# A change to a kernel

A Trainium2 kernel in raw Bass. Each change is traced through the code before it is run; then its result is given, and at the end why.

## The inputs

From the reference program:

~~~python
D_MODEL = 1024
BATCH = 1
SEQ = 512
DEPTH = 1
RET_HEADS = 4
RET_DK = 128
RET_DV = 128
RET_WIDTH = RET_HEADS * RET_DV
RET_CHUNK = 128
ROPE_BASE = 10000.0
DIFF_HEADS = 4
DIFF_DK = 64
DIFF_DV = 128
DIFF_WIDTH = DIFF_HEADS * DIFF_DV
Q_BLOCK = 128
MIX_WIDTH = RET_WIDTH + DIFF_WIDTH
COL_SIZES = (RET_HEADS * RET_DK, RET_HEADS * RET_DK, RET_WIDTH, RET_WIDTH,
             DIFF_HEADS * 2 * DIFF_DK, DIFF_HEADS * 2 * DIFF_DK, DIFF_WIDTH)
IN_COLS = sum(COL_SIZES)
COL_SPLITS = tuple(int(s) for s in np.cumsum(COL_SIZES)[:-1])
PEER_HEADS = 8
PEER_N_KEYS = 128
PEER_N_EXPERTS = PEER_N_KEYS * PEER_N_KEYS
PEER_D_QUERY = 256
PEER_D_HALF = PEER_D_QUERY // 2
PEER_TOPK = 16
PEER_TOKEN_CHUNK = 128
DEEPNORM_ALPHA = (2.0 * DEPTH) ** 0.25
DEEPNORM_BETA = (8.0 * DEPTH) ** -0.25
LN_EPS = 1e-5
kernel_name = "hymba_retnet_diffattn_peer_deepnorm"
_drawn_inputs = setup_inputs
def setup_inputs(seed: int = 0) -> dict:
    key = jax.random.key(seed)
    ks = jax.random.split(key, 24)
    nrm = lambda k, shape, s: jax.random.normal(k, shape, jnp.float32) * s
    L = DEPTH
    beta = DEEPNORM_BETA
    col_scale = jnp.concatenate([
        jnp.full((COL_SIZES[0] + COL_SIZES[1],), 1.0),
        jnp.full((COL_SIZES[2],), beta),
        jnp.full((COL_SIZES[3] + COL_SIZES[4] + COL_SIZES[5],), 1.0),
        jnp.full((COL_SIZES[6],), beta),
    ]).astype(jnp.float32)
    w_in = nrm(ks[1], (L, D_MODEL, IN_COLS), D_MODEL ** -0.5) * col_scale
    return {
        "x": nrm(ks[0], (BATCH, SEQ, D_MODEL), 1.0),
        "w_in": w_in,
        "ret_gn_g": 1.0 + nrm(ks[2], (L, RET_WIDTH), 0.02),
        "ret_gn_b": nrm(ks[3], (L, RET_WIDTH), 0.02),
        "diff_lambda_q1": nrm(ks[4], (L, DIFF_DK), 0.1),
        "diff_lambda_k1": nrm(ks[5], (L, DIFF_DK), 0.1),
        "diff_lambda_q2": nrm(ks[6], (L, DIFF_DK), 0.1),
        "diff_lambda_k2": nrm(ks[7], (L, DIFF_DK), 0.1),
        "diff_subln_g": 1.0 + nrm(ks[8], (L, DIFF_WIDTH), 0.02),
        "w_out": nrm(ks[9], (L, MIX_WIDTH, D_MODEL), MIX_WIDTH ** -0.5 * beta),
        "ln1_g": 1.0 + nrm(ks[10], (L, D_MODEL), 0.02),
        "ln1_b": nrm(ks[11], (L, D_MODEL), 0.02),
        "peer_w_query": nrm(ks[12], (L, D_MODEL, PEER_HEADS * PEER_D_QUERY), D_MODEL ** -0.5),
        "peer_sub_keys": nrm(ks[13], (L, PEER_HEADS, 2, PEER_N_KEYS, PEER_D_HALF), PEER_D_HALF ** -0.5),
        "peer_u": nrm(ks[14], (L, PEER_N_EXPERTS, D_MODEL), D_MODEL ** -0.5),
        "peer_v": nrm(ks[15], (L, PEER_N_EXPERTS, D_MODEL), beta),
        "ln2_g": 1.0 + nrm(ks[16], (L, D_MODEL), 0.02),
        "ln2_b": nrm(ks[17], (L, D_MODEL), 0.02),
    }
def setup_inputs(seed=0):
    import zlib
    import numpy as np
    out = dict(_drawn_inputs(seed))
    spreads = {}
    factors = {'ret_gn_g': 3.17, 'ret_gn_b': 3.066, 'diff_subln_g': 2.763, 'ln2_g': 2.856, 'ln2_b': 2.874}
    for name, (base, spread) in spreads.items():
        noise = np.random.default_rng([zlib.crc32(name.encode()), seed]).standard_normal(out[name].shape)
        drawn = base * np.exp(spread * noise) if base else spread * noise
        out[name] = __import__('jax').numpy.asarray(drawn.astype(out[name].dtype))
    for name, factor in factors.items():
        out[name] = (out[name] * factor).astype(out[name].dtype)
    return out
~~~

## The kernel

This version passes the check below. Parts that the changes do not touch are left out, as marked.

~~~python
import concourse.bass as bass
from concourse import mybir
from contextlib import ExitStack
fp32 = mybir.dt.float32
i32 = mybir.dt.int32
u32 = mybir.dt.uint32
ALU = mybir.AluOpType
ACT = mybir.ActivationFunctionType
AX = mybir.AxisListType
P = 128
S = 512
D = 1024
KD = D // P
NB = S // P
H = 4
HW = 512
DK = 64
HC = 16
PH = 8
TOPK = 16
E = PH * TOPK
ALPHA = 2.0 ** 0.25
# ... lines 23 to 26 left out
WAVES = [[0], [1, 2, 3]]
NW = 2
RING = 8
HALF = RING // 2
LAG = 40
U_GROUPS = E // RING
V_GROUPS = (E - LAG) // RING
MIXED = (NB - 1) * E // HALF
# ... lines 35 to 43 stand in the diff
DVE_SLOT = 1
DVE_SLOTS = [r for r in range(RING) if r not in PE_SLOTS]
RQ, RK, RV, RG, DQ, DKK, DV = range(7)
WIN, WOUT, WQ = 7, 2, 4
PER_WAVE = WIN + WOUT + WQ
def proj_fills():
    out = []
    for w, blocks in enumerate(WAVES):
# ... lines 52 to 57 left out
FILLS = proj_fills()
def takes(n, who):
    return sum(f[3] == who for f in FILLS[:n])
def rots(n):
    return sum(f[1] in (RQ, RK) for f in FILLS[:n])
def gates(n):
    return sum(f[1] == RG for f in FILLS[:n])
# ... lines 65 to 75 stand in the diff
    return (b * E - (E - LAG)) // HALF
def build(nc, x, xT, w_in, ret_gn_g, ret_gn_b, lq1, lk1, lq2, lk2, subln_g, w_out, ln1_g, ln1_b,
          w_query, keysT, peer_u, peer_v, ln2_g, ln2_b, decay, rope, ident_in, mask_in, decay_far, out):
    ctx = ExitStack()
    with ctx:
# ... lines 81 to 84 left out
        wt = sb("wt", [P, NW, KD, HW])
        actT = sb("actT", [P, KD, S])
        xs = sb("xs", [P, NB, D])
        qT = sb("qT", [P, H, 3 * P])
        kT = sb("kT", [P, H, S])
        rv = sb("rv", [P, NB, HW])
        swish = sb("swish", [P, 3, HW])
# ... lines 92 to 95 left out
        dec = sb("dec", [P, 2, HW])
# ... lines 97 to 99 left out
        ident = sb("ident", [P, P])
# ... lines 101 to 107 left out
        sT = wide[:, :].rearrange("p (j n) -> p j n", j=NB)
        mixT = wide[:, 0:D].rearrange("p (k t) -> p k t", k=KD)
        work = sb("work", [P, 2 * HW])
# ... lines 111 to 126 left out
        st = sb("st", [P, 4, 6])
        mv = sb("mv", [P, 4, 2])
        rstd = sb("rstd", [P, 4])
# ... lines 130 to 135 left out
        lam_in = sb("lam_in", [P, 4, DK])
        lam = sb("lam", [P, 4])
        gsum = sb("gsum", [P, PH])
        scores = {0: wide[:], 1: rv[:].rearrange("p b n -> p (b n)"), 2: kT[:].rearrange("p h n -> p (h n)"),
                  3: dkT[:].rearrange("p h n -> p (h n)")}
# ... lines 141 to 146 stand in the diff
        x_landed = sem("x_landed")
        x_rest_landed = sem("x_rest_landed")
        rope_landed = sem("rope_landed")
        tabs_landed = sem("tabs_landed")
# ... lines 151 to 154 left out
        row_landed = [sem(f"row_landed{i}") for i in range(RING)]
        stored = sem("stored")
        proj_ready = sem("proj_ready")
        rot_turned = sem("rot_turned")
        ret_scored = sem("ret_scored")
# ... lines 160 to 163 left out
        mix_turned = sem("mix_turned")
        mixer_ready = sem("mixer_ready")
# ... lines 166 to 168 left out
        proj_taken_act = sem("proj_taken_act")
        tanh_ready = sem("tanh_ready")
        rot_taken = sem("rot_taken")
# ... lines 172 to 174 left out
        mix_taken = sem("mix_taken")
        x1_taken = sem("x1_taken")
# ... lines 177 to 180 left out
        scores_stored = sem("scores_stored")
# ... lines 182 to 184 left out
        proj_taken_dve = sem("proj_taken_dve")
        rot_ready = sem("rot_ready")
        ret_decayed = sem("ret_decayed")
        ret_normed = sem("ret_normed")
        max_ready = sem("max_ready")
        a_ready = sem("a_ready")
        mix_ready = sem("mix_ready")
        x1_ready = sem("x1_ready")
        experts_ready = sem("experts_ready")
        slot_used = [sem(f"slot_used{i}") for i in range(RING)]
        weights_ready = sem("weights_ready")
# ... lines 196 to 204 left out
        def wslot(w, i):
            n = w * PER_WAVE + i
            return n % NW, 16 * (n // NW + 1)
# ... lines 208 to 307 left out
        def _(pe):
            fill = [0]
            def add_rows(n, odd, diags, slots=PE_SLOTS, start=False, stop=False):
                for r in slots:
# ... lines 312 to 318 left out
                    last.then_inc(slot_used[r], 1)
            def beside(halves):
                for k in halves:
                    add_rows(AT_V + k // 2, (AT_V + k // 2) % 2, k // 2 * len(PE_SLOTS), pe_slots(k), start=k < 2)
            def add_block(b):
                lo = AT_MIXED + turn_of(b) if b else AT_V + PE_BESIDE // 2
                hi = AT_MIXED + turn_of(b + 1) if b < NB - 1 else AT_TAIL + TAIL
# ... lines 326 to 330 left out
                pairs = (hi - lo - 1) // 2
# ... lines 332 to 337 left out
            def turn(n):
                pe.wait_ge(rot_ready, n + 1)
                if n:
                    pe.wait_ge(rot_taken, n)
                for h in range(H):
                    last = nc.tensor.transpose(W[:, 3, h * P:(h + 1) * P], work[:, h * P:(h + 1) * P], ident[:])
                last.then_inc(rot_turned, 1)
# ... lines 345 to 351 stand in the diff
                    wide_tile = g in (DQ, DKK)
                    parts = (range(H) if w else [None]) if wide_tile else blocks
                    for part in parts:
                        n = fill[0]
                        assert FILLS[n][:3] == (w, g, part)
                        if n >= 3:
                            who = FILLS[n - 3][3]
                            pe.wait_ge(proj_taken_act if who == "act" else proj_taken_dve, takes(n - 2, who))
                        bank = W[:, n % 3, :]
                        if not wide_tile:
                            for k in range(KD):
                                last = nc.tensor.matmul(bank, actT[:, k, part * P:(part + 1) * P],
                                                        wt[:, slot, k, :], start=(k == 0), stop=(k == KD - 1))
                        else:
                            for h in (range(H) if part is None else [part]):
                                at = h * P if part is None else 0
                                for k in range(KD):
                                    last = nc.tensor.matmul(bank[:, at:at + n_tok], wt[:, slot, k, h * P:(h + 1) * P],
                                                            actT[:, k, toks], start=(k == 0), stop=(k == KD - 1))
                        last.then_inc(proj_ready, 1)
# ... lines 372 to 409 stand in the diff
                    last.then_inc(diff_scored, 1)
                score(0)
# ... lines 412 to 453 stand in the diff
                toks = slice(blocks[0] * P, (blocks[-1] + 1) * P)
                pe.wait_ge(x1_taken, 2 * (blocks[-1] + 1))
                pe.wait_ge(keys_landed, 16)
                fq = 16 if w else 4
                for s in range(WQ):
                    slot, landed = wslot(w, WIN + WOUT + s)
                    pe.wait_ge(w_landed[slot], landed)
                    for i in range(4):
# ... lines 462 to 464 left out
                        dst = W[:, 2 + n % 2, 0:n_tok] if w else W[:, 2 + n % 2, i * P:(i + 1) * P]
                        for k in range(KD):
                            last = nc.tensor.matmul(dst, wt[:, slot, k, i * P:(i + 1) * P], actT[:, k, toks],
                                                    start=(k == 0), stop=(k == KD - 1))
                        if w or i == 3:
                            last.then_inc(query_ready, 1)
# ... lines 471 to 473 left out
                    for j in range(len(blocks)):
                        n = (4 if w else 0) + s * len(blocks) + j
                        if n - (4 if w else 0) >= 2:
                            pe.wait_ge(scores_stored, n - 1)
                        for i in range(4):
                            last = nc.tensor.matmul(W[:, n % 2, i * P:(i + 1) * P], qq[:, i, j * P:(j + 1) * P],
                                                    keys[:, 4 * s + i, :], start=True, stop=True)
                        last.then_inc(keys_scored, 1)
                    if w:
# ... lines 483 to 499 stand in the diff
        def _(act):
            fill = [0]
            def take_rotated(w):
                n = rotated[0]
                f = [f for f in FILLS if f[1] in (RQ, RK)][n]
                act.wait_ge(rot_turned, n + 1)
                b = f[2]
                q = b - WAVES[w][0]
                dst = qT[:, :, q * P:(q + 1) * P] if f[1] == RQ else kT[:, :, b * P:(b + 1) * P]
                nc.scalar.activation(dst, W[:, 3, :].rearrange("p (h t) -> p h t", h=H), ACT.Copy).then_inc(rot_taken, 1)
                rotated[0] += 1
            rotated = [0]
            def project(w, blocks):
                n_tok = len(blocks) * P
                toks = slice(blocks[0] * P, (blocks[-1] + 1) * P)
                for f in [f for f in FILLS if f[0] == w]:
                    n = fill[0]
                    g, part = f[1], f[2]
                    bank = W[:, n % 3, :]
                    if g == RG:
                        act.wait_ge(proj_ready, n + 1)
                        act.wait_ge(rot_ready, rots(n))
                        act.wait_ge(proj_taken_dve, takes(n, "dve"))
                        nc.scalar.activation(work[:, HW:2 * HW], bank, ACT.Tanh, scale=0.5).then_inc(tanh_ready, 1)
                    elif g not in (RQ, RK):
# ... lines 525 to 529 left out
                        elif part is None:
                            src = bank.rearrange("p (h t) -> p h t", h=H)
                            dst = dqT[:, :, 0:P] if g == DQ else dkT[:, :, 0:P]
                        else:
                            src = bank[:, 0:n_tok]
                            dst = dqT[:, part, :] if g == DQ else dkT[:, part, toks]
                        nc.scalar.activation(dst, src, ACT.Copy).then_inc(proj_taken_act, 1)
# ... lines 537 to 539 left out
            def diagonals(n, odd, weight, slots=PE_SLOTS):
                for r in slots:
                    m = PE_SLOTS.index(r)
                    act.wait_ge(slot_used[r], n)
                    nc.scalar.sem_inc(diag_tick, 1)
                    nc.scalar.activation(diag[:, odd, m, :], ident[:], ACT.Copy,
                                         scale=gate[:, bass.ds(weight(r), 1)]).then_inc(diag_ready, 1)
            def beside(halves):
                for k in halves:
                    n = AT_V + k // 2
                    if n < AT_MIXED:
                        diagonals(n, n % 2, lambda r: (n - AT_V) * RING + r, pe_slots(k))
# ... lines 552 to 578 stand in the diff
                for h in range(H):
# ... lines 580 to 594 stand in the diff
                    act.wait_ge(query_ready, n + 1)
                    if w and n % 4 == 0 and n > 4:
                        act.wait_ge(keys_scored, 4 + (n // 4 - 1) * 3)
                    if not w and n:
                        act.wait_ge(keys_scored, n)
                    src = W[:, 2 + n % 2, :]
                    if w:
                        dst, src = qq[:, n % 4, 0:n_tok], src[:, 0:n_tok]
                    else:
                        dst, src = qq[:, :, 0:P], src.rearrange("p (i t) -> p i t", i=4)
                    nc.scalar.activation(dst, src, ACT.Copy).then_inc(query_taken, 1)
                    if w:
                        beside(beside_query(n - 4))
                    if not w or n % 4 == 3:
                        s = n // 4 - 1 if w else n
                        for j, b in enumerate(blocks):
                            m = (4 + 3 * s if w else s) + j
                            act.wait_ge(keys_scored, m + 1)
                            nc.scalar.activation(scores[b][:, s * HW:(s + 1) * HW], W[:, m % 2, :],
                                                 ACT.Copy).then_inc(scores_stored, 1)
            def token_to_psum(b):
# ... lines 616 to 621 stand in the diff
                last.then_inc(token_in_psum, 1)
            def last_dot(q):
                if q < 4:
                    act.wait_ge(slot_used[RING - 1], (q + 1) * QUARTER // RING + 1)
                else:
                    act.wait_ge(slot_used[RING - 2], AT_MIXED + (q - 3) * PERIOD + 1)
            def gelu(lo, hi):
                cols = slice(lo * QUARTER, hi * QUARTER)
                act.wait_ge(experts_ready, hi)
                nc.scalar.activation(gate[:, cols], gate[:, cols], ACT.Exp).then_inc(gate_exp_ready, 1)
                last_dot(hi - 1)
                nc.scalar.activation(hid[:, cols], hid[:, cols], ACT.Gelu).then_inc(gelu_ready, 1)
# ... lines 634 to 648 stand in the diff
                if q == 4:
                    mixed_diagonals(PE_BESIDE // 2 - V_GROUPS, PERIOD)
                    continue
                if q % 4 == 0:
# ... lines 653 to 656 left out
                act.wait_ge(weights_ready, q - 3)
                mixed_diagonals(first + 2, first + PERIOD)
            gelu(4 * NB - 1, 4 * NB)
            for i in range(TAIL):
                if i == 1:
                    act.wait_ge(weights_ready, 4 * NB - 3)
                diagonals(AT_TAIL + i, (AT_TAIL + i) % 2, lambda r: NB * E - LAG + i * RING + r)
        @block.vector
        def _(dve):
            steps = [0]
            def link(ins):
                steps[0] += 1
                ins.then_inc(dve_step, 1)
                dve.wait_ge(dve_step, steps[0])
            def links(made):
                for ins in made:
                    steps[0] += 1
                    ins.then_inc(dve_step, 1)
                dve.wait_ge(dve_step, steps[0])
# ... lines 676 to 682 left out
            def dots(lo, hi):
                if lo == 0:
                    dve.wait_ge(token_in_psum, 1)
                def group(i, rows):
                    for r in rows:
                        dot(r, i, i * RING + r)
                by_halves(lo, hi, range(RING), group)
# ... lines 690 to 706 left out
            def sums(lo, hi):
                def group(i, rows):
                    for r in rows:
                        n = i + AT_V
                        m = DVE_SLOTS.index(r)
                        add_halves(0, r, n, i * RING + r, i * len(DVE_SLOTS) + m,
                                   DVE_SLOTS[m - 1], n + 2 if m else n + 1)
                by_halves(lo, hi, DVE_SLOTS, group)
            def mixed(b, lo, hi):
                with dve.Fori(0, hi - lo) as i:
                    n = i + (AT_MIXED + lo)
                    for r in range(0, DVE_SLOT, 2):
                        dot(r, n, i * HALF + (E + lo * HALF + r // 2))
                    r = DVE_SLOT
                    dve.wait_ge(row_landed[r], n * 16 + 16)
                    dve.wait_ge(slot_used[r], n + 1)
                    STT(out=xs[:, b, :], in0=ring[:, r, :], scalar=gate[:, bass.ds(i * HALF + (E - LAG + lo * HALF + r // 2), 1)],
                        in1=xs[:, b, :], op0=ALU.mult, op1=ALU.add).then_inc(slot_used[r], 1)
                    for r in range(DVE_SLOT + 1, RING, 2):
                        dot(r, n, i * HALF + (E + lo * HALF + r // 2))
# ... lines 727 to 733 left out
            def weights(lo, hi):
                cols = slice(lo * QUARTER, hi * QUARTER)
                calls = max(hi - 3, 1)
                dve.wait_ge(gate_exp_ready, calls)
                heads = (hi - lo) * 2
                g = gate[:, cols].rearrange("p (h k) -> p h k", h=heads)
                link(nc.vector.reduce_sum(gsum[:, 0:heads], g, AX.X))
                link(nc.vector.reciprocal(gsum[:, 0:heads], gsum[:, 0:heads]))
                link(TT(out=g, in0=g, in1=gsum[:, 0:heads].unsqueeze(2).to_broadcast([P, heads, TOPK]), op=ALU.mult))
                dve.wait_ge(gelu_ready, calls)
                TT(out=gate[:, cols], in0=gate[:, cols], in1=hid[:, cols], op=ALU.mult).then_inc(weights_ready, 1)
                dve.wait_ge(weights_ready, calls)
            def residual(b):
                link(TS(xs[:, b, :], xs[:, b, :], ALPHA, None, ALU.mult))
# ... lines 748 to 763 left out
            def join_sums(b):
                if b < NB - 1:
                    n, slots = AT_MIXED + turn_of(b + 1), (DVE_SLOT, PE_SLOTS[-1])
                else:
                    n, slots = AT_TAIL + TAIL, (DVE_SLOTS[-1], PE_SLOTS[-1])
                for r in slots:
                    dve.wait_ge(slot_used[r], n + 1)
                TT(out=xs[:, b, :], in0=xs[:, b, :], in1=ACC[:], op=ALU.add).then_inc(sum_read, 1)
                dve.wait_ge(sum_read, b + 1)
            def finish(b):
                dve.wait_ge(ln2_landed, 32)
                normalise(b, xs[:, b, :], lng).then_inc(block_done, 1)
            proj = [f for f in enumerate(FILLS)]
            def rotary(n):
                b = FILLS[n][2]
                src = W[:, n % 3, :].rearrange("p (h n) -> p h n", h=H)
# ... lines 780 to 784 left out
                if rots(n):
                    dve.wait_ge(rot_turned, rots(n))
# ... lines 787 to 789 left out
                TT(out=t[:, :, 64:P], in0=src[:, :, 0:64], in1=sin, op=ALU.mult).then_inc(proj_taken_dve, 1)
                dve.wait_ge(proj_taken_dve, takes(n + 1, "dve"))
                link(TT(out=a[:, :, 0:64], in0=a[:, :, 0:64], in1=t[:, :, 0:64], op=ALU.subtract))
                TT(out=a[:, :, 64:P], in0=a[:, :, 64:P], in1=t[:, :, 64:P], op=ALU.add).then_inc(rot_ready, 1)
            def swish_gate(n):
                w, b = FILLS[n][0], FILLS[n][2]
                dve.wait_ge(tanh_ready, gates(n) + 1)
                STT(out=swish[:, b - WAVES[w][0], :], in0=work[:, HW:2 * HW], scalar=1.0, in1=W[:, n % 3, :],
# ... lines 798 to 830 stand in the diff
                link(TT(out=W[:, 0:2, b * P:keys_n], in0=W[:, 0:2, b * P:keys_n],
                        in1=mask[:].unsqueeze(1).to_broadcast([P, 2, P]), op=ALU.add))
                link(nc.vector.reduce_max(smax[:], W[:, 0:2, 0:keys_n], AX.X))
                TS(nmax[:], smax[:], -DK ** -0.5, None, ALU.mult).then_inc(max_ready, 1)
            def softmax_join(b, h):
                keys_n = (b + 1) * P
                dve.wait_ge(exps_ready, H * b + h + 1)
                link(nc.vector.reciprocal(rz[:], zsum[:]))
                link(TS(rz[:, 1:2], rz[:, 1:2], lam[:, 0:1], None, ALU.mult))
                link(TS(probs[:, 1, 0:keys_n], probs[:, 1, 0:keys_n], rz[:, 1:2], None, ALU.mult))
                STT(out=probs[:, 0, 0:keys_n], in0=probs[:, 0, 0:keys_n], scalar=rz[:, 0:1], in1=probs[:, 1, 0:keys_n],
# ... lines 842 to 847 stand in the diff
                    ins = STT(out=work[:, HW + h * P:HW + (h + 1) * P], in0=W[:, 2, h * P:(h + 1) * P],
                              scalar=rstd[:, h:h + 1], in1=gn[:, 2, h * P:(h + 1) * P], op0=ALU.mult, op1=ALU.mult)
                ins.then_inc(mix_ready, 1)
            def ln1(b):
# ... lines 852 to 859 stand in the diff
                best_pairs()
                best_experts(b, s)
            def best_keys(b, s):
                dve.wait_ge(scores_stored, 4 + 3 * s + b if b else s + 1)
                sc = [scores[b][:, s * HW + i * P:s * HW + (i + 1) * P] for i in range(4)]
# ... lines 865 to 882 left out
            def best_experts(b, s):
# ... lines 884 to 900 left out
                STT(out=idx[:, at:at + n], in0=sel[:, 0, :], scalar=float(P), in1=sel[:, 1, :],
                    op0=ALU.mult, op1=ALU.add).then_inc(experts_ready, 1)
# ... lines 903 to 911 left out
            nc.vector.reduce_sum(lam[:, 0:2], lam_v[:, :, 0, :], AX.X).then_inc(lam_dots_ready, 1)
            dve.wait_ge(tabs_landed, 5 * 16)
            link(TS(gn[:, 0:2, :], gn[:, 0:2, :], 0.5, None, ALU.mult))
            link(TS(gn[:, 2, :], gn[:, 2, :], 1.0 - LAMBDA_INIT, None, ALU.mult))
# ... lines 916 to 923 stand in the diff
            diff_norm(0)
# ... lines 925 to 1006 stand in the diff
            tail(1, TAIL)
            join_sums(NB - 1)
            finish(NB - 1)
def constants():
# ... lines 1011 to 1033 left out
    tables, decay_far = constants()
# ... lines 1035 to 1045 left out
~~~

## The check

Each version is built for the chip and then run in the instruction-level simulator with its race detector on. The run must end, and the outputs must be finite and agree with the reference within bounds. A version can fail by a data race, a semaphore race, a deadlock, NaN or inf, wrong values, a read of memory that it has not written, or a refusal by the build. The simulator fills memory that was never written with NaN and refuses most reads of bytes that still belong to an earlier tile. The race detector takes semaphore waits and drains, with what follows from them, as order. Queue order serves between TensorE's matmuls and transposes, except in the row-tile case below; on another engine it does not order a compute instruction's write after an earlier compute instruction's read, whatever the distance. It also counts as data races, when nothing orders them, two engines on one PSUM bank and 32-partition quadrant, reads included; two matmuls from different row tiles of one tiling mode into one bank and quadrant; and two Pool instructions in which different Q7 cores both read or both write the same 16 partitions, the cores being counted from each operand's start partition. A wait on an engine's compute instruction covers its earlier compute instructions. Most reads of SBUF or PSUM bytes last written under another tensor's name are refused, padding included.

## Change 1, to the kernel above

~~~diff
--- before.py
+++ after.py
@@ -35,9 +35,9 @@
 TAIL = LAG // RING
 AT_V, AT_MIXED = U_GROUPS, U_GROUPS + V_GROUPS
 AT_TAIL = AT_MIXED + MIXED
-BESIDE_MIXER = [1, 1, 1, 1, 1, 3]
-BESIDE_QUERY = [0, 1, 1, 0] + [1] * 12
-PE_BESIDE = 2 * sum(BESIDE_MIXER) + sum(BESIDE_QUERY)
+BESIDE_MIXER = [1, 1, 1, 1, 1, 1, 1]
+BESIDE_QUERY = [0, 1, 1, 1] + [1] * 12
+PE_BESIDE = (sum(BESIDE_MIXER) + sum(BESIDE_QUERY)) // 2 * 2
 QUARTER = E // 4
 PERIOD = QUARTER // HALF
 PE_SLOTS = [3, 5, 7]
@@ -65,11 +65,11 @@
 def tiles_before(b):
     return b * (b + 1) // 2
 def beside_mixer(b, step):
-    before = (b - 2) * sum(BESIDE_MIXER) + sum(BESIDE_MIXER[:step])
-    return range(before, before + BESIDE_MIXER[step]) if b > 1 else []
+    before = sum(BESIDE_MIXER[:step])
+    return range(before, before + BESIDE_MIXER[step]) if b == NB - 1 else []
 def beside_query(t):
-    before = 2 * sum(BESIDE_MIXER) + sum(BESIDE_QUERY[:t])
-    return range(before, before + BESIDE_QUERY[t])
+    before = sum(BESIDE_MIXER) + sum(BESIDE_QUERY[:t])
+    return range(before, min(before + BESIDE_QUERY[t], PE_BESIDE))
 def pe_slots(k):
     return [r for r in PE_SLOTS if r // HALF == k % 2]
 def turn_of(b):
@@ -141,6 +141,13 @@
         W = ctx.enter_context(nc.psum_tensor("W", [P, 4, HW], fp32))
         X = ctx.enter_context(nc.psum_tensor("X", [P, D], fp32))
         ACC = ctx.enter_context(nc.psum_tensor("ACC", [P, D], fp32))
+        def ret_bank(b):
+            return 3 if b else 2
+        def out_banks(b, ph):
+            if b == 0:
+                return [W[:, 2 * ph + half, :] for half in range(2)]
+            Y = ACC if b == 1 else X
+            return [Y[:, half * HW:(half + 1) * HW] for half in range(2)]
         w_landed = [sem(f"w_landed{i}") for i in range(NW)]
         xT_landed = sem("xT_landed")
         xT_rest_landed = sem("xT_rest_landed")
@@ -345,7 +352,6 @@
             def project(w, blocks):
                 toks = slice(blocks[0] * P, (blocks[-1] + 1) * P)
                 n_tok = len(blocks) * P
-                turned = 0
                 for g in range(WIN):
                     slot, landed = wslot(w, g)
                     pe.wait_ge(w_landed[slot], landed)
@@ -372,38 +378,52 @@
                         fill[0] += 1
                         if n and FILLS[n - 1][0] == w and FILLS[n - 1][1] in (RQ, RK):
                             turn(rots(n) - 1)
-                return
-            def retention(w, b):
-                q = b - WAVES[w][0]
-                for jb in range(b + 1):
-                    n = tiles_before(b) + jb
-                    if jb < 2:
-                        if b in (0, 1):
-                            pe.wait_ge(proj_taken_act, takes(fill[0], "act"))
-                            pe.wait_ge(proj_taken_dve, takes(fill[0], "dve"))
-                            pe.wait_ge(rot_taken, rots(fill[0]))
-                        else:
-                            pe.wait_ge(x1_taken, 2 * b)
+                        if w and g in (DQ, DKK, DV):
+                            retention_step(n - fills_before_diff)
+            RETENTION = [(1, (0, 1)), (1, None), (2, (0, 1)), (2, (2,)), (2, None), (3, (0, 1)), (3, (2, 3)), (3, None)]
+            fills_before_diff = sum((f[0], f[1]) < (1, DQ) for f in FILLS)
+            def retention_step(t):
+                if t == 0:
+                    pe.wait_ge(rot_taken, rots(len(FILLS)))
+                    pe.wait_ge(proj_taken_act, takes(fills_before_diff, "act"))
+                if 0 < t <= len(RETENTION):
+                    b, keys_of = RETENTION[t - 1]
+                    if keys_of is None:
+                        retention_mix(b)
                     else:
-                        pe.wait_ge(ret_decayed, n - 1)
-                    for h in range(H):
-                        last = nc.tensor.matmul(W[:, jb % 2, h * P:(h + 1) * P], kT[:, h, jb * P:(jb + 1) * P],
-                                                qT[:, h, q * P:(q + 1) * P], start=True, stop=True)
-                    last.then_inc(ret_scored, 1)
+                        for jb in keys_of:
+                            retention_score(b, jb)
+            def retention_score(b, jb):
+                q = b - (b > 0)
+                n = tiles_before(b) + jb
+                if b == 0:
+                    pe.wait_ge(proj_taken_act, takes(fill[0], "act"))
+                    pe.wait_ge(proj_taken_dve, takes(fill[0], "dve"))
+                    pe.wait_ge(rot_taken, rots(fill[0]))
+                elif n > 2:
+                    pe.wait_ge(ret_decayed, n - 1)
+                for h in range(H):
+                    bank = ACC[:, jb % 2 * HW:(jb % 2 + 1) * HW] if b else W[:, 0, :]
+                    last = nc.tensor.matmul(bank[:, h * P:(h + 1) * P], kT[:, h, jb * P:(jb + 1) * P],
+                                            qT[:, h, q * P:(q + 1) * P], start=True, stop=True)
+                last.then_inc(ret_scored, 1)
+            def retention_mix(b):
                 pe.wait_ge(ret_decayed, tiles_before(b + 1))
                 if b > 1:
-                    pe.wait_ge(x1_ready, b)
+                    pe.wait_ge(ret_normed, b)
                 for h in range(H):
                     for jb in range(b + 1):
-                        last = nc.tensor.matmul(W[:, 2, h * P:(h + 1) * P], sT[:, jb, h * P:(h + 1) * P],
+                        last = nc.tensor.matmul(W[:, ret_bank(b), h * P:(h + 1) * P], sT[:, jb, h * P:(h + 1) * P],
                                                 rv[:, jb, h * P:(h + 1) * P], start=(jb == 0), stop=(jb == b))
                 last.then_inc(ret_mixed, 1)
-            def diff(w, b):
-                q = b - WAVES[w][0]
+            def diff(b):
+                q = b - (b > 0)
                 keys_n = (b + 1) * P
                 def score(h):
-                    if h:
+                    if h or b > 1:
                         pe.wait_ge(exps_ready, H * b + h)
+                    elif b == 1:
+                        pe.wait_ge(proj_taken_act, takes(fill[0], "act"))
                     for c in range(2):
                         last = nc.tensor.matmul(W[:, c, 0:keys_n], dqT[c * DK:(c + 1) * DK, h, q * P:(q + 1) * P],
                                                 dkT[c * DK:(c + 1) * DK, h, 0:keys_n], start=True, stop=True)
@@ -412,42 +432,59 @@
                 for h in range(H):
                     if h < H - 1:
                         score(h + 1)
-                    beside(beside_mixer(b, 1 + h))
+                    if b > 1 and h == 0:
+                        turn_mixed(b - 1)
+                    elif b > 1 and h < 3:
+                        out_half(b - 1, h - 1)
+                    beside(beside_mixer(b, h))
                     n = H * b + h
                     pe.wait_ge(a_ready, n + 1)
-                    if n and h:
+                    if b == 1 and h == 0:
+                        pe.wait_ge(ret_normed, NB)
+                    elif n:
                         pe.wait_ge(a_taken, n)
                     for kb in range(b + 1):
                         last = nc.tensor.transpose(W[:, 3, kb * P:(kb + 1) * P], probs[:, 0, kb * P:(kb + 1) * P], ident[:])
                     last.then_inc(a_turned, 1)
                     pe.wait_ge(a_taken, n + 1)
-                    if h == 0:
-                        pe.wait_ge(ret_normed, b + 1)
+                    if h == 0 and b == 0:
+                        pe.wait_ge(ret_normed, 1)
+                    elif h == 0 and b > 1:
+                        pe.wait_ge(mix_ready, b)
                     for kb in range(b + 1):
                         last = nc.tensor.matmul(W[:, 2, h * P:(h + 1) * P], aT[:, kb * P:(kb + 1) * P],
                                                 dv[:, kb, h * P:(h + 1) * P], start=(kb == 0), stop=(kb == b))
                 last.then_inc(diff_mixed, 1)
-            def mixer_out(w, b):
+            def turn_mixed(b):
                 pe.wait_ge(mix_ready, b + 1)
+                if b == 1:
+                    pe.wait_ge(ret_decayed, tiles_before(NB))
+                elif b == 2:
+                    pe.wait_ge(slot_used[RING - 1], U_GROUPS + 1)
+                elif b == 3:
+                    pe.wait_ge(x1_taken, 2 * b)
+                q = b - (b > 0)
                 for half in range(2):
                     for k in range(4):
-                        c = 4 * half + k
-                        last = nc.tensor.transpose(W[:, half, k * P:(k + 1) * P], work[:, c * P:(c + 1) * P], ident[:])
+                        src = swish[:, q, :] if half == 0 else work[:, HW:2 * HW]
+                        dst = out_banks(b, 0)[half]
+                        last = nc.tensor.transpose(dst[:, k * P:(k + 1) * P], src[:, k * P:(k + 1) * P], ident[:])
                     last.then_inc(mix_turned, 1)
+            def out_half(b, half):
                 pe.wait_ge(mix_taken, 2 * (b + 1))
-                for half in range(2):
-                    slot, landed = wslot(w, WIN + half)
-                    pe.wait_ge(w_landed[slot], landed)
-                    for k in range(KD):
-                        last = nc.tensor.matmul(W[:, 2 + half, :], mixT[:, k, :], wt[:, slot, k, :],
-                                                start=(k == 0), stop=(k == KD - 1))
-                    last.then_inc(mixer_ready, 1)
-                beside(beside_mixer(b, 1 + H))
+                slot, landed = wslot(int(b > 0), WIN + half)
+                pe.wait_ge(w_landed[slot], landed)
+                for k in range(KD):
+                    last = nc.tensor.matmul(out_banks(b, 1)[half], mixT[:, k, :], wt[:, slot, k, :],
+                                            start=(k == 0), stop=(k == KD - 1))
+                last.then_inc(mixer_ready, 1)
+            def turn_x1(b):
                 pe.wait_ge(x1_ready, b + 1)
                 for half in range(2):
                     for k in range(4):
                         c = 4 * half + k
-                        last = nc.tensor.transpose(W[:, half, k * P:(k + 1) * P], xs[:, b, c * P:(c + 1) * P], ident[:])
+                        last = nc.tensor.transpose(out_banks(b, 0)[half][:, k * P:(k + 1) * P],
+                                                   xs[:, b, c * P:(c + 1) * P], ident[:])
                     last.then_inc(x1_turned, 1)
             def query(w, blocks):
                 n_tok = len(blocks) * P
@@ -483,17 +520,32 @@
                         beside(beside_query(4 * s + 3))
             pe.wait_ge(xT_landed, 16)
             pe.wait_ge(rope_landed, 32)
-            for w, blocks in enumerate(WAVES):
-                if w:
-                    pe.wait_ge(scores_stored, 4)
-                    pe.wait_ge(xT_rest_landed, 16)
-                project(w, blocks)
-                for b in blocks:
-                    retention(w, b)
-                    beside(beside_mixer(b, 0))
-                    diff(w, b)
-                    mixer_out(w, b)
-                query(w, blocks)
+            project(0, WAVES[0])
+            retention_score(0, 0)
+            retention_mix(0)
+            diff(0)
+            turn_mixed(0)
+            out_half(0, 0)
+            out_half(0, 1)
+            turn_x1(0)
+            query(0, WAVES[0])
+            pe.wait_ge(scores_stored, 4)
+            pe.wait_ge(xT_rest_landed, 16)
+            project(1, WAVES[1])
+            diff(1)
+            diff(2)
+            turn_x1(1)
+            pe.wait_ge(x1_taken, 4)
+            diff(3)
+            turn_x1(2)
+            turn_mixed(3)
+            beside(beside_mixer(3, 4))
+            out_half(3, 0)
+            beside(beside_mixer(3, 5))
+            out_half(3, 1)
+            beside(beside_mixer(3, 6))
+            turn_x1(3)
+            query(1, WAVES[1])
             for b in range(NB):
                 add_block(b)
         @block.scalar
@@ -552,27 +604,29 @@
                     else:
                         diagonals(n, n % 2, lambda r: E - LAG + (n - AT_MIXED) * HALF + r // 2, pe_slots(k))
             def mixed_diagonals(lo, hi):
-                per = 2 if hi > lo + 1 else 1
-                with act.Fori(0, (hi - lo) // per) as i:
-                    for j in range(per):
-                        at = lo + j
-                        diagonals(i * per + (AT_MIXED + at), (AT_MIXED + at) % 2,
-                                  lambda r: i * (per * HALF) + (E - LAG + at * HALF + r // 2))
-            def attention(w, b):
+                def group(i, at):
+                    diagonals(i + (AT_MIXED + at), (AT_MIXED + at) % 2, lambda r: i * HALF + (E - LAG + at * HALF + r // 2))
+                pairs = (hi - lo) // 2
+                if pairs:
+                    with act.Fori(0, pairs) as i:
+                        for j in range(2):
+                            group(i * 2, lo + j)
+                if (hi - lo) % 2:
+                    group(0, hi - 1)
+            def attention(b):
                 keys_n = (b + 1) * P
-                if b == 2:
-                    act.wait_ge(weights_ready, 1)
-                beside(beside_mixer(b, 0))
                 for h in range(H):
                     n = H * b + h
                     act.wait_ge(max_ready, n + 1)
-                    if h:
+                    if n:
                         act.wait_ge(a_turned, n)
                     for c in range(2):
                         last = nc.scalar.activation(probs[:, c, 0:keys_n], W[:, c, 0:keys_n], ACT.Exp,
                                                     bias=nmax[:, c:c + 1], scale=DK ** -0.5, accum_out=zsum[:, c:c + 1])
                     last.then_inc(exps_ready, 1)
-                    beside(beside_mixer(b, 1 + h))
+                    if b > 1 and h == 0:
+                        take_mixed(b - 1)
+                    beside(beside_mixer(b, h))
                     act.wait_ge(a_turned, n + 1)
                     nc.scalar.activation(aT[:, 0:keys_n], W[:, 3, 0:keys_n], ACT.Copy).then_inc(a_taken, 1)
                 act.wait_ge(diff_mixed, b + 1)
@@ -580,15 +634,18 @@
                     last = nc.scalar.activation(probs[:, 1, h * P:(h + 1) * P], W[:, 2, h * P:(h + 1) * P], ACT.Square,
                                                 accum_out=ssq[:, h:h + 1])
                 last.then_inc(squares_ready, 1)
-                beside(beside_mixer(b, 1 + H))
+            def take_mixed(b):
                 for half in range(2):
                     act.wait_ge(mix_turned, 2 * b + half + 1)
                     nc.scalar.activation(mixT[:, 4 * half:4 * half + 4, :],
-                                         W[:, half, :].rearrange("p (k t) -> p k t", k=4), ACT.Copy).then_inc(mix_taken, 1)
+                                         out_banks(b, 0)[half].rearrange("p (k t) -> p k t", k=4),
+                                         ACT.Copy).then_inc(mix_taken, 1)
+            def take_x1(b):
                 for half in range(2):
                     act.wait_ge(x1_turned, 2 * b + half + 1)
                     nc.scalar.activation(actT[:, 4 * half:4 * half + 4, b * P:(b + 1) * P],
-                                         W[:, half, :].rearrange("p (k t) -> p k t", k=4), ACT.Copy).then_inc(x1_taken, 1)
+                                         out_banks(b, 0)[half].rearrange("p (k t) -> p k t", k=4),
+                                         ACT.Copy).then_inc(x1_taken, 1)
             def query(w, blocks):
                 n_tok = len(blocks) * P
                 for n in range(4, 20) if w else range(4):
@@ -616,6 +673,8 @@
                 act.wait_ge(x1_ready, b + 1)
                 if b:
                     last_dot(b * 4 - 1)
+                if b == 1:
+                    act.wait_ge(x1_taken, 2 * NB)
                 for half in range(2):
                     last = nc.scalar.activation(X[:, half * HW:(half + 1) * HW], xs[:, b, half * HW:(half + 1) * HW],
                                                 ACT.Copy)
@@ -634,15 +693,24 @@
             project(0, WAVES[0])
             act.wait_ge(lam_dots_ready, 1)
             nc.scalar.activation(lam[:, 2:4], lam[:, 0:2], ACT.Exp).then_inc(lam_exp_ready, 1)
-            attention(0, 0)
+            attention(0)
+            take_mixed(0)
+            take_x1(0)
             token_to_psum(0)
             query(0, WAVES[0])
             project(1, WAVES[1])
-            attention(1, 1)
+            attention(1)
+            attention(2)
+            take_x1(1)
             gelu(0, 4)
+            act.wait_ge(weights_ready, 1)
+            attention(3)
+            take_x1(2)
+            take_mixed(3)
+            for step in range(4, 7):
+                beside(beside_mixer(3, step))
+            take_x1(3)
             token_to_psum(1)
-            attention(1, 2)
-            attention(1, 3)
             query(1, WAVES[1])
             for q in range(4, 4 * NB):
                 first = (q - 4) * PERIOD
@@ -798,33 +866,35 @@
                     op0=ALU.add, op1=ALU.mult).then_inc(proj_taken_dve, 1)
             def fills_of(w, g):
                 return [n for n, f in enumerate(FILLS) if f[0] == w and f[1] == g]
-            def decay_scores(b):
-                for jb in range(b + 1):
-                    off = b - jb
-                    dve.wait_ge(ret_scored, tiles_before(b) + jb + 1)
-                    if off < 2:
-                        TT(out=sT[:, jb, :], in0=W[:, jb % 2, :], in1=dec[:, off, :], op=ALU.mult).then_inc(ret_decayed, 1)
-                    else:
-                        for h in range(H):
-                            ins = STT(out=sT[:, jb, h * P:(h + 1) * P], in0=W[:, jb % 2, h * P:(h + 1) * P],
-                                      scalar=decay_far[h] ** (off - 1), in1=dec[:, 1, h * P:(h + 1) * P],
-                                      op0=ALU.mult, op1=ALU.mult)
-                        ins.then_inc(ret_decayed, 1)
-            def retention_norm(w, b):
+            def decay_scores(b, jb):
+                off = b - jb
+                dve.wait_ge(ret_scored, tiles_before(b) + jb + 1)
+                src = ACC[:, jb % 2 * HW:(jb % 2 + 1) * HW] if b else W[:, 0, :]
+                if off < 2:
+                    TT(out=sT[:, jb, :], in0=src, in1=dec[:, off, :], op=ALU.mult).then_inc(ret_decayed, 1)
+                else:
+                    for h in range(H):
+                        ins = STT(out=sT[:, jb, h * P:(h + 1) * P], in0=src[:, h * P:(h + 1) * P],
+                                  scalar=decay_far[h] ** (off - 1), in1=dec[:, 1, h * P:(h + 1) * P],
+                                  op0=ALU.mult, op1=ALU.mult)
+                    ins.then_inc(ret_decayed, 1)
+            def retention_norm(b):
+                R = W[:, ret_bank(b), :]
+                q = b - (b > 0)
                 dve.wait_ge(ret_mixed, b + 1)
-                links([nc.vector.bn_stats(st[:, h, :], W[:, 2, h * P:(h + 1) * P]) for h in range(H)])
+                links([nc.vector.bn_stats(st[:, h, :], R[:, h * P:(h + 1) * P]) for h in range(H)])
                 links([nc.vector.bn_aggr(mv[:, h, :], st[:, h, :]) for h in range(H)])
                 link(TS(rstd[:], mv[:, :, 1], EPS, None, ALU.add))
                 inverse_root(H)
                 for h in range(H):
-                    ins = TS(work[:, h * P:(h + 1) * P], W[:, 2, h * P:(h + 1) * P], mv[:, h, 0:1], rstd[:, h:h + 1],
+                    ins = TS(work[:, h * P:(h + 1) * P], R[:, h * P:(h + 1) * P], mv[:, h, 0:1], rstd[:, h:h + 1],
                              ALU.subtract, ALU.mult)
                     if h == H - 1:
                         ins.then_inc(ret_normed, 1)
                 dve.wait_ge(ret_normed, b + 1)
                 link(TT(out=work[:, 0:HW], in0=work[:, 0:HW], in1=gn[:, 0, :], op=ALU.mult))
                 link(TT(out=work[:, 0:HW], in0=work[:, 0:HW], in1=gn[:, 1, :], op=ALU.add))
-                link(TT(out=work[:, 0:HW], in0=work[:, 0:HW], in1=swish[:, b - WAVES[w][0], :], op=ALU.mult))
+                link(TT(out=swish[:, q, :], in0=work[:, 0:HW], in1=swish[:, q, :], op=ALU.mult))
             def softmax_max(b, h):
                 keys_n = (b + 1) * P
                 dve.wait_ge(diff_scored, H * b + h + 1)
@@ -842,6 +912,8 @@
                     op0=ALU.mult, op1=ALU.add).then_inc(a_ready, 1)
             def diff_norm(b):
                 dve.wait_ge(squares_ready, b + 1)
+                if b:
+                    dve.wait_ge(mix_turned, 2 * b)
                 link(TS(rstd[:], ssq[:], 1.0 / P, EPS, ALU.mult, ALU.add))
                 inverse_root(H)
                 for h in range(H):
@@ -852,8 +924,8 @@
                 if b == 1:
                     dve.wait_ge(x_rest_landed, 16)
                 dve.wait_ge(mixer_ready, 2 * (b + 1))
-                link(STT(out=xs[:, b, :], in0=xs[:, b, :], scalar=ALPHA, in1=W[:, 2:4, :].rearrange("p a n -> p (a n)"),
-                         op0=ALU.mult, op1=ALU.add))
+                src = W[:, 2:4, :].rearrange("p a n -> p (a n)") if b == 0 else ACC[:] if b == 1 else X[:]
+                link(STT(out=xs[:, b, :], in0=xs[:, b, :], scalar=ALPHA, in1=src, op0=ALU.mult, op1=ALU.add))
                 normalise(b, xs[:, b, :], lng).then_inc(x1_ready, 1)
             def retrieve(b, s):
                 best_keys(b, s)
@@ -916,8 +988,8 @@
             dve.wait_ge(lam_exp_ready, 1)
             link(TT(out=lam[:, 1:2], in0=lam[:, 3:4], in1=lam[:, 2:3], op=ALU.subtract))
             link(TS(lam[:, 0:1], lam[:, 1:2], -LAMBDA_INIT, None, ALU.add))
-            decay_scores(0)
-            retention_norm(0, 0)
+            decay_scores(0, 0)
+            retention_norm(0)
             for h in range(H):
                 softmax_max(0, h)
                 softmax_join(0, h)
@@ -925,82 +997,84 @@
             dve.wait_ge(x_landed, 16)
             dve.wait_ge(ln1_landed, 32)
             ln1(0)
+            taken = [0]
+            def rows(n):
+                for k in range(taken[0], taken[0] + n):
+                    if k < 2 * U_GROUPS:
+                        dots(k, k + 1)
+                    else:
+                        sums(k - 2 * U_GROUPS, k + 1 - 2 * U_GROUPS)
+                taken[0] += n
             retrieve(0, 0)
             retrieve(0, 1)
-            dots(0, 2)
+            rows(2)
             retrieve(0, 2)
             turned = fills_of(1, RQ) + fills_of(1, RK)
             rotary(turned[0])
-            dots(2, 3)
+            rows(1)
             retrieve(0, 3)
-            k = 3
             for n in turned[1:]:
                 rotary(n)
-                dots(k, k + 1)
-                k += 1
+                rows(1)
             for n in fills_of(1, RG):
-                dots(k, k + 2)
+                rows(2)
                 swish_gate(n)
-                k += 2
-            dots(k, 22)
-            decay_scores(1)
-            dots(22, 23)
-            retention_norm(1, 1)
-            k = 23
-            for h in range(H):
-                softmax_max(1, h)
-                dots(k, k + 1)
-                softmax_join(1, h)
-                k += 1
-            diff_norm(1)
-            dots(k, 30)
-            dots(30, 32)
-            ln1(1)
-            weights(0, 4)
-            residual(0)
-            k = 0
-            for b in (2, 3):
-                decay_scores(b)
-                sums(k, k + 1)
-                retention_norm(1, b)
-                k += 1
+            dve.wait_ge(rot_turned, rots(len(FILLS)))
+            rows(1)
+            for b in range(1, NB):
+                for jb in range(b + 1):
+                    decay_scores(b, jb)
+                    if jb % 2:
+                        rows(1)
+                if b % 2 == 0:
+                    rows(1)
+                retention_norm(b)
+            for b in range(1, NB):
                 for h in range(H):
                     softmax_max(b, h)
-                    sums(k, k + 1)
+                    if b < 3 and taken[0] < 2 * U_GROUPS or b == 3:
+                        rows(1)
                     softmax_join(b, h)
-                    k += 1
+                if b > 1:
+                    ln1(b - 1)
                 diff_norm(b)
-                sums(k, k + 3)
-                k += 3
-                ln1(b)
-            sums(k, 17)
+                if b == 2:
+                    rows(2 * U_GROUPS - taken[0])
+                    weights(0, 4)
+                    residual(0)
+            rows(2)
+            ln1(3)
+            k = taken[0] - 2 * U_GROUPS
+            last = 2 * V_GROUPS
+            sums(k, last - 5)
             best_keys(1, 0)
-            sums(17, 19)
+            sums(last - 5, last - 3)
             best_pairs()
-            sums(19, 21)
+            sums(last - 3, last - 1)
             best_experts(1, 0)
-            sums(21, 22)
+            sums(last - 1, last)
             dve.wait_ge(slot_used[DVE_SLOTS[-1]], AT_MIXED + 1)
             for q in range(4, 4 * NB):
                 b, s = divmod(q + 1, 4)
                 first = (q - 4) * PERIOD
                 if q % 4 == 0:
                     dve.wait_ge(token_in_psum, q // 4 + 1)
-                b_sum = (q * QUARTER - LAG) // E
-                mixed(b_sum, first, first + 1)
+                summed = (E - LAG + first * HALF) // E
+                mixed(summed, first, first + 1)
                 if q > 4:
                     weights(q - 1, q)
-                mixed(b_sum, first + 1, first + 2)
-                if q % 4 == 1:
-                    join_sums(q // 4 - 1)
-                    residual(q // 4)
-                b_sum = (q - 1) // 4
+                mixed(summed, first + 1, first + 2)
+                turn = first + 2 == turn_of(summed + 1)
+                if turn:
+                    join_sums(summed)
+                    summed += 1
+                    residual(summed)
                 for i, step in enumerate((lambda: best_keys(b, s), best_pairs, lambda: best_experts(b, s))):
                     if b < NB:
                         step()
-                    mixed(b_sum, first + 2 * i + 2, first + 2 * i + 4)
-                    if i == 1 and q % 4 == 1:
-                        finish(q // 4 - 1)
+                    mixed(summed, first + 2 * i + 2, first + 2 * i + 4)
+                    if i == 1 and turn:
+                        finish(summed - 1)
             dve.wait_ge(slot_used[DVE_SLOT], AT_TAIL + 1)
             tail(0, 1)
             weights(4 * NB - 1, 4 * NB)
~~~

### Trace

1. The hunks in order.
- `BESIDE_MIXER`, `BESIDE_QUERY`, `PE_BESIDE`: the share of half-groups that PE adds beside the mixer and the query.
- `beside_mixer` now serves only block 3, and `beside_query` is capped.
- `ret_bank`, `out_banks`: retention mix in W bank 2 (b=0) or 3; mixer output and transposes in W, ACC (b=1) or X (b=2,3).
- PE: retention of blocks 1 to 3 moves between the diff fills of `project(1)`, with scores in ACC. `diff`, `turn_mixed`, `out_half`, `turn_x1` are split and reordered.
- ACT: `mixed_diagonals` is rewritten; `take_mixed` and `take_x1` are split; new call order.
- DVE: per-tile decay, `swish` as retention output, new waits in `diff_norm`, `rows`, derived turns.

2. Counts. V_GROUPS = (128-40)/8 = 11 and U_GROUPS = 16. The mixer sum is 7 and the query sum 15, so `PE_BESIDE` = 22 = 2*11. `beside_query(15)` gives range(21,22), and t=0 gives none. `add_block(0)` starts at AT_V+11 = AT_MIXED, and ACT at q=4 runs `mixed_diagonals(0, 8)`. Both engines therefore start at the same group. Its weights run from column 88 to 119, all from the first `weights(0, 4)`.

3. Fills. Assuming the hidden `proj_fills` follows the group order, wave 0 has 7 and wave 1 has 3+3+3+3+4+4+3 = 23. `fills_before_diff` = 19, so t runs 0 to 10 and all eight RETENTION entries are issued at t=1..8.

4. Are the retention operands ready? At t=0 PE waits `rot_taken` 8 (all qT, kT copied, bank 3 read out) and `proj_taken_act` for the first 19 fills (rv). The last transpose was queued after fill 13, so that wait can be met.

5. ACC bank reuse in scores, `jb % 2`. Tiles n=1,2 (b=1) are ACC's first use. n=3 waits `ret_decayed` 2, covering n=1; n=4 waits 3, covering n=2; n=5 waits 4, covering n=3. n=6 waits only 5, yet bank 0 was last used by n=5, which needs 6. Is that a hole? `retention_mix(2)` precedes it on PE and waits `tiles_before(3)` = 6, which closes it. n=8 waits 7 and n=9 waits 8, both enough.

6. sT and bank 3. DVE may overwrite sT for b+1 only after PE read it: `retention_norm(b)` waits `ret_mixed` b+1 first. Bank 3 for b=2,3 waits `ret_normed` b, posted by the last read of R. The fills stay in banks 0 to 2.

7. `swish[:, q, :]` as output. Blocks 0 and 1 share q=0. The wave 1 `swish_gate` comes after DVE's `ln1(0)`, whose `mixer_ready` 2 follows PE's `turn_mixed(0)`. The last gate is fill 18; fill 21 waits for its taker, and `retention_mix(1)` is queued after fill 21, so `ret_mixed` carries the gate to `retention_norm(1)`. `work[:, 0:HW]`, read by PE's rotary transposes, is guarded by the added `dve.wait_ge(rot_turned, rots(len(FILLS)))`.

8. `diff(1)`. Score 0 waits all ACT takes, so banks 0 to 2 are free. The first transpose into bank 3 waits `ret_normed` 4. For b>1, score 0 waits `exps_ready` 4b and bank 2 waits `mix_ready` b, after `diff_norm(b-1)` read it. For b=0, the waits in `retention_score(0, 0)` and `ret_normed` 1 cover banks 0, 3 and 2.

9. ACC for block 1. `turn_mixed(1)` waits `ret_decayed` 10; `out_half(1, 0)` waits `mix_taken` 4; `turn_x1(1)` waits `x1_ready` 2, after the linked read in `ln1(1)`. PE's sums then start in ACC inside `diff(3)`, behind `pe.wait_ge(x1_taken, 4)`. This matters because the Trainium skill's PSUM page makes two engines on one bank and quadrant a collision; every handover here has a wait.

10. X for blocks 2 and 3. X holds token 0, read by the dots. `turn_mixed(2)` waits `slot_used[7]` ≥ 17, the value `last_dot(3)` also uses for the last of 16 groups. `turn_x1(2)` follows `ln1(2)`. `turn_mixed(3)` waits `x1_taken` 6. `token_to_psum(1)` waits `x1_taken` 8, hence after `ln1(3)` and the last transposes. Closed at each handover.

11. mixT lies over sT. `take_mixed(1)` waits `mix_turned`, posted by PE after `retention_mix(3)`. For b=2 and 3, PE's transposes come after `out_half(b-1)`. The upper half of work is rewritten in `diff_norm(b)` only after `mix_turned` 2b; with b=3 that is 6, posted in `diff(3)` at h=0, before DVE needs it.

12. Does the new order deadlock? DVE at b=2: joins, `ln1(1)` (needs `out_half(1, 1)`, issued at h=2), `diff_norm(2)` (needs squares from ACT's `attention(2)`), then the remaining dots and `weights(0, 4)`. ACT runs `take_x1(1)` and `gelu(0, 4)` before waiting `weights_ready` 1. PE waits `x1_taken` 4, which ACT gives before gelu. No cycle.

13. Row counts. 2+1+5+6+1 = 15; decays add 1, 2, 2, giving 20; softmax of b=1,2 adds 8, giving 28; `rows(4)` reaches 32. Block 3 adds 4, then 2, so k = 6 and `sums(6, 17)` follows, ending at 22.

14. Ring progress. Before `ln1(3)` DVE has done halves 0 to 5. PE's half 6 (group 19, slot 3) needs group 18's low slots freed by half 4, already done. DVE's halves 4 and 5 need PE halves up to 3, issued in `diff(3)`. In the query, `sums` up to 16 needs PE half 13 at t=7, which needs ACT and `sums` up to 11. `best_keys(1, 0)` needs the first stage's scores. PE's half 21 needs sums 19, after that. The body of `by_halves` is left out; the printed calls already give it odd and even bounds.

15. Query banks. Bank 2 was read by `diff_norm(3)` before `mix_ready` 4, awaited in `turn_mixed(3)`; bank 3 by `a_taken` 16; banks 0,1 through `a_ready`. actT blocks 1 to 3 are overwritten after `project(1)` has read them, in PE order.

16. Turns. `turn_of` gives 10, 42, 74; first+2 at q=5, 9, 13 gives the same. `summed` starts 0, 1, 2 there and steps to q//4, so joins and finishes keep their places. `mixed_diagonals` keeps parity as `i * 2` is even; an odd remainder takes plain integers.

17. Weighing. No fault was found. The riskiest new access is PE writing X in `turn_mixed(2)` where the dots read token 0; `pe.wait_ge(slot_used[RING - 1], U_GROUPS + 1)` closes it. Residual doubt lies in the omitted DMA waits and scratch tiles. The forecast is a pass.

Verdict before the run: it passes the check (chance of passing: 82 in 100).

### Result

The version passed the check.

## Why change 1 passed

A near version deadlocked:

~~~text
DeadlockException: Deadlock detected!
simulate(): machine quiescent with 14 timeline(s) still parked — deadlock:
  The program has branches, so an instruction said to be still to come may never run.
  Core 0: PE is stuck at I-3141 (Matmult, kernel.py:323): diag_ready (Sem146) is 333 and must be >= 334. Everything found on this core that adds to it has run; ACT I-4843 (Activation, kernel.py:597) is the last in program order.
[cut]
~~~

From that version to this one:

~~~diff
--- before.py
+++ after.py
@@ -37,5 +37,5 @@
 AT_TAIL = AT_MIXED + MIXED
 BESIDE_MIXER = [1, 1, 1, 1, 1, 1, 1]
-BESIDE_QUERY = [0, 1, 1, 0] + [1] * 12
+BESIDE_QUERY = [0, 1, 1, 1] + [1] * 12
 PE_BESIDE = (sum(BESIDE_MIXER) + sum(BESIDE_QUERY)) // 2 * 2
 QUARTER = E // 4
@@ -605,10 +605,13 @@
                         diagonals(n, n % 2, lambda r: E - LAG + (n - AT_MIXED) * HALF + r // 2, pe_slots(k))
             def mixed_diagonals(lo, hi):
-                per = 2 if hi > lo + 1 else 1
-                with act.Fori(0, (hi - lo) // per) as i:
-                    for j in range(per):
-                        at = lo + j
-                        diagonals(i * per + (AT_MIXED + at), (AT_MIXED + at) % 2,
-                                  lambda r: i * (per * HALF) + (E - LAG + at * HALF + r // 2))
+                def group(i, at):
+                    diagonals(i + (AT_MIXED + at), (AT_MIXED + at) % 2, lambda r: i * HALF + (E - LAG + at * HALF + r // 2))
+                pairs = (hi - lo) // 2
+                if pairs:
+                    with act.Fori(0, pairs) as i:
+                        for j in range(2):
+                            group(i * 2, lo + j)
+                if (hi - lo) % 2:
+                    group(0, hi - 1)
             def attention(b):
                 keys_n = (b + 1) * P
~~~

The riskiest count is diagonals per engine. PE waits on `diag_ready` for three per group; V_GROUPS 11, MIXED 96 and TAIL 5 make 112 groups, so 336. Here the mixer and query lists sum to 7 + 15 = 22 halves, or 11 groups. `add_block(0)` then starts at AT_MIXED, and ACT's `mixed_diagonals(PE_BESIDE // 2 - V_GROUPS, PERIOD)` is (0, 8): eight groups, four pairs.

In the near version the query list summed to 14, so 21 rounded down to 20 and the call was (-1, 8): nine groups. Its `act.Fori(0, (hi - lo) // per)` with `per` 2 made four trips, eight groups, and lost one. ACT's total was 30 + 24 + 264 + 15 = 333, exactly the reported value; PE wanted 334, the first row of the 112th group. The message names both engines.

The query entry makes the span even, and `if (hi - lo) % 2: group(0, hi - 1)` emits an odd group. For the (0, 8) call the even span alone suffices; whether either edit alone passes was not run. The original kernel, with `PE_BESIDE` 30, had (4, 8), also even. The rule, that producer and consumer counts must agree, comes from the code and the message.

On a chip. No chip run of this version is shown, and a pass in the simulator leaves that open.

The trace in hindsight. Step 2 decided it: it recounted 22 halves and matched PE's start with ACT's (0, 8). Step 16 checked the odd remainder without saying that the removed loop lost it. Recounted: 19 fills before the diff fills, ret_decayed waits, 15, 20, 28 and 32 rows, `k` 6, turns 10, 42, 74. No step's conclusion is false, but two are loose: in step 2 the diagonals of the (0, 8) call read columns from 89 to 119, since `r // 2` is 1 to 3 on the PE slots and DVE's slot takes column 88; and in step 8 bank 0 for b=0 also needs the wait on `ret_decayed` 1 in `retention_mix(0)`, which the step leaves out. Step 14 rested on left-out lines (the row gathers and `by_halves`), step 3 on the hidden fill order; the pass settles for the simulator the doubts on ring progress and omitted DMA waits. Step 17 named the X handover as riskiest; its wait does hold, but the near failure lay in the diagonal count.

To carry over. When a retuned schedule moves the bounds of a loop that is unrolled by two, count the groups producer and consumer emit for the new bounds, since a floor division silently drops an odd last group.
